# A change to a kernel

A Trainium2 kernel in raw Bass. Each change is traced through the code before it is run; then its result is given, and at the end why.

## The inputs

From the reference program:

~~~python
D_MODEL = 1024
BATCH = 1
SEQ = 512
DEPTH = 1
D_MIX = D_MODEL
GLA_HEADS = 4
GLA_DV = D_MIX // 2 // GLA_HEADS
GLA_DK = GLA_DV // 2
GLA_LOWRANK = 16
GLA_TAU = 16.0
GLA_CHUNK = 64
SWA_HEADS = 8
SWA_KV_HEADS = 2
SWA_HD = (D_MIX - GLA_HEADS * GLA_DV) // SWA_HEADS
SWA_WINDOW = 128
D_FF = 2816
CONV_K = 3
EPS = 1e-6
GLA_Q = GLA_HEADS * GLA_DK
GLA_K = GLA_HEADS * GLA_DK
GLA_V = GLA_HEADS * GLA_DV
GLA_R = GLA_HEADS * GLA_DV
SWA_Q = SWA_HEADS * SWA_HD
SWA_K = SWA_KV_HEADS * SWA_HD
SWA_V = SWA_KV_HEADS * SWA_HD
SPLITS = (GLA_Q, GLA_K, GLA_V, GLA_R, GLA_LOWRANK, SWA_Q, SWA_K, SWA_V)
P_IN = sum(SPLITS)
DEPTH_2 = 2
N_MIXERS = 3
HEAD_DIM = 64
BLOCK = 128
D_FF_2 = 4 * D_MODEL
A_HEADS = D_MODEL // HEAD_DIM
A_GROUPS = ((128, 1, 6), (512, 4, 5), (2048, 16, 5))
B_HEADS = D_MODEL // (2 * HEAD_DIM)
C_HEADS = D_MODEL // HEAD_DIM
C_KV_HEADS = 4
C_GROUP = C_HEADS // C_KV_HEADS
GRID_W = 64
ROPE_THETA = 10000.0
AXIS_ROPE_DIM = HEAD_DIM // 2
def setup_inputs(seed=0):
    out = dict(first_inputs(seed))
    for name, value in second_inputs(seed + 1).items():
        if name != "x":
            out[name + "_2"] = value
    return out
def setup_inputs(seed=0):
    import zlib
    import numpy as np
    out = dict(_drawn_inputs(seed))
    spreads = {}
    factors = {'mix_norm': 3.506,
     'b_alpha': 3.941,
     'gla_norm': 7.061,
     'q_norm': 8.0,
     'k_norm': 8.0,
     'sinks': 17.351,
     'ffn_norm': 4.826,
     'conv_b': 4.433,
     'norm_mix_g_2': 5.208,
     'norm_final_g_2': 8.303,
     'b_lambda_2': 4.96,
     'b_subln_g_2': 64.0,
     'norm_mlp_g_2': 8.0}
    for name, (base, spread) in spreads.items():
        noise = np.random.default_rng([zlib.crc32(name.encode()), seed]).standard_normal(out[name].shape)
        drawn = base * np.exp(spread * noise) if base else spread * noise
        out[name] = __import__('jax').numpy.asarray(drawn.astype(out[name].dtype))
    for name, factor in factors.items():
        out[name] = (out[name] * factor).astype(out[name].dtype)
    return out
~~~

## The kernel

This version passes the check below. Parts that the changes do not touch are left out, as marked.

~~~python
import math
from contextlib import ExitStack
import numpy as np
import concourse.bass as bass
from concourse import mybir
F32 = mybir.dt.float32
F32R = mybir.dt.float32r
ALU = mybir.AluOpType
ACT = mybir.ActivationFunctionType
P = 128
S = 512
D = 1024
KD = D // P
NQ = S // P
# ... lines 15 to 30 left out
N_IN = 18
# ... lines 32 to 34 left out
T_OUT = T_IN + N_IN
# ... lines 36 to 59 left out
for _name, _w in [("ident", P), ("flip", P), ("mean_d", P), ("mean_128", P), ("mean_64", P), ("gla_mask", P), ("reset", S)]:
# ... lines 61 to 64 left out
def program(nc, x_in, params, consts, sel, buckets, swa_table, weights, tables, out):
    with ExitStack() as ctx:
        def sb(name, shape, dt=F32):
            return ctx.enter_context(nc.sbuf_tensor(name, shape, dt))
        def sem(name):
            return ctx.enter_context(nc.semaphore(name))
        x = sb("x", [P, KD, S])
        xn_hi = sb("xn_hi", [P, KD, S], F32R)
        xn_lo = sb("xn_lo", [P, KD, S], F32R)
        ff_hi = sb("ff_hi", [P, KD, S], F32R)
        ff_lo = sb("ff_lo", [P, KD, S], F32R)
# ... lines 76 to 87 stand in the diff
        rstd_h = sb("rstd_h", [P, S])
        mx = sb("mx", [P, 2, 8])
        nm = sb("nm", [P, 2, 8])
        sm = sb("sm", [P, 2, 8])
        rc = sb("rc", [P, 2, 8])
        es = sb("es", [P, 2, 8])
        lse_nm = sb("lse_nm", [P, PAIRS, 8])
# ... lines 95 to 100 stand in the diff
        G = banks[0:2]
        SC = banks[2:4]
        TR = banks[4:6]
        OB = banks[6]
        MB = banks[7]
        def pcol(name, a=0, b=None):
            s, e = _cols[name]
            return par[:, s + a:(e if b is None else s + b)]
# ... lines 109 to 119 left out
        evac = [sem(f"evac{i}") for i in range(2)]
# ... lines 121 to 136 left out
        swn_sq, swn_ss, swn_done = sem("swn_sq"), sem("swn_ss"), sem("swn_done")
        swv_t, swv_done = sem("swv_t"), sem("swv_done")
        swa_hi, swa_lo = sem("swa_hi"), sem("swa_lo")
# ... lines 140 to 146 stand in the diff
                                                      sem("post_hi"), sem("post_lo"))
        scaled_out, final_ready, final_pool = sem("scaled_out"), sem("final_ready"), sem("final_pool")
        sel_in = sem("sel_in")
# ... lines 150 to 155 stand in the diff
        at = {"dve": 0, "act": 0, "pe": 0}
        def link(key, eng, ins):
            at[key] += 1
            ins.then_inc(chains[key], 1)
            eng.wait_ge(chains[key], at[key])
        class Core:
            def __init__(self, n, pairs_out, ranges):
                self.n = n
                self.lse_kept = sem(f"{n}_lse")
                self.vt_done = sem(f"{n}_vt")
                self.v_ready = sem(f"{n}_v")
                self.scored = sem(f"{n}_scored")
# ... lines 168 to 174 stand in the diff
                self.copied = sem(f"{n}_copied")
                self.o_done = sem(f"{n}_o")
# ... lines 177 to 180 left out
        def qkv_tile(l, p, u, j):
            i = 3 * u + j
            if isinstance(p, int):
                return T_QKV[l] // 2 + (3 * p + j) // 2, i % 2
            return T_QKV[l] // 2 + 3 * p[0] + i // 2, i % 2
# ... lines 186 to 188 left out
        att = [Core("dil", 2, lambda p, n: (max(0, n - 1), min(NQ, n + 2)) if near(p) else (n, n + 1)),
# ... lines 190 to 192 left out
        kd_tok = [v.rearrange("p (t f) -> p t f", t=NQ) for v in (flat_bias[:, 6 * S:7 * S], z[:, Z_SV])]
        gv_tok = flat_bias[:, 2 * S:6 * S].rearrange("p (h t f) -> p h t f", h=GH, t=NQ)
        swa_bias = flat_bias[:, 0:2 * S].rearrange("p (a h s) -> p a h s", a=2, h=2)
        state = prob[:].rearrange("p a b s -> p (a b s)").rearrange("p (j c f) -> p j c f", j=2, c=NCH)
        gla_bank = [OB, MB, TR[0], TR[1]]
        gla_rstd = [qkv[:, i // 2, 2 * (i % 2)] for i in range(GH)]
        bucket = flat_bias[0:32, 0:2560]
        table_sb = prob[0:16].rearrange("p a b s -> p a (b s)")
        swa_pT = v_tok[:, 1]
        acc = tmp[:, 2]
        eps_col = small[:, 96:97]
# ... lines 204 to 212 stand in the diff
        GROUPS = [(0, 6), (6, 11), (11, 16)]
        GATES = [0, 3, 5, 6]
        gate_bank = [SC[0], SC[1], TR[0], TR[1]]
# ... lines 216 to 219 left out
        def _(sp):
# ... lines 221 to 232 left out
            def bias_load(core, table, p, q_, used):
                if used is not None:
                    sp.wait_ge(core.maxed, used)
                if core is swa:
                    sp.dma_start(swa_bias[:, q_], table[p]).then_inc(bias_in[q_], 16)
                elif core is att[0] and not near(p):
                    sp.dma_start(bias[:, q_, :, 3 * P:4 * P], toeplitz(tables[2], p)).then_inc(bias_in[q_], 16)
                else:
                    sp.dma_start(bias[:, q_], toeplitz(table, p)).then_inc(bias_in[q_], 16)
            sp.dma_start(par[:], params).then_inc(par_in, 16)
            for i, (a, b) in enumerate(X_PARTS):
# ... lines 244 to 285 left out
        def _(pool):
            def split_lo(m, p_, first=False):
# ... lines 288 to 290 left out
                nc.gpsimd.tensor_tensor(w_lo[:, p_], stage[:, p_], w_hi[:, p_].bitcast(F32),
                                        ALU.subtract).then_inc(lo_ready, 1)
# ... lines 293 to 302 left out
        def _(pe):
            def tile(m, p_, hi, lo, nk=KD, ready=None, late=None, between=None):
                pe.wait_ge(hi_ready, 2 * m + p_ + 1)
                if not (isinstance(m, int) and m == 0):
                    pe.wait_ge(evac[p_], m)
# ... lines 308 to 335 left out
            def part(t, hi, lo, ks, first=False, last=False):
                m, p_ = t // 2, t % 2
                if first:
                    pe.wait_ge(hi_ready, t + 1)
                    pe.wait_ge(lo_ready, t + 1)
                    pe.wait_ge(evac[p_], m)
# ... lines 342 to 350 left out
            def tiles(t0, t1, hi, lo, nk=KD, ready=None, n=None):
                if ready is not None:
                    tile(t0 // 2, 0, hi, lo, nk, ready)
                    if n is not None:
# ... lines 355 to 371 left out
            def scores(c, p, q_, n, qT, kT):
                a, b = c.ranges(p, n)
                for h in range(2):
# ... lines 375 to 382 stand in the diff
                    i = c.halves_out * n + h
                    pe.wait_ge(c.scaled, 4 * c.halves_out * p + i + 1)
                    if not (isinstance(p, int) and p == 0 and i < 2):
                        pe.wait_ge(c.copied, 4 * c.halves_out * p + i - 1)
                    for j in range(b - a):
                        mm = pe.transpose(TR[i % 2][:, j * P:(j + 1) * P], prob[:, n % 2, h, j * P:(j + 1) * P],
                                          ident if c is swa else ccol("flip"))
                    mm.then_inc(c.turned, 1)
            def values(c, p, v, pt):
# ... lines 392 to 394 left out
                if c is att[0]:
# ... lines 396 to 406 left out
            def swa_values(p, n):
# ... lines 408 to 411 left out
                for h in range(2):
                    for j in range(b - a):
                        mm = pe.matmul(OB[:, n * P:(n + 1) * P], v_tok[:, 0, h, a + j], swa_pT[:, n % 2, 2 * h + j],
                                       start=(h == 0 and j == 0), stop=(h == 1 and j == b - a - 1))
                mm.then_inc(swa.pv_done, 1)
            def token_major(p, n):
                h = 4 * (p - 2) + n
                if 0 <= h < GH + 2:
                    if h < GH:
                        t = Z_GV + h
                        pe.wait_ge(evac[t % 2], t // 2 + 1)
                        src = z[:, t]
                    else:
                        pe.wait_ge(gla_keys, 6)
                        src = qkv[:, h - GH, 2]
# ... lines 427 to 431 left out
            def swa_norm(i):
# ... lines 433 to 435 left out
                pe.matmul(SC[i % 2][:], ccol("mean_64"), tmp[:, i % 2], start=True, stop=True).then_inc(swn_ss, 1)
# ... lines 437 to 461 left out
            pe.wait_ge(evac[1], 1)
# ... lines 463 to 522 left out
            def mean_square(i):
# ... lines 524 to 526 left out
                pe.matmul(SC[i % 2][:], ccol("mean_128"), tmp[:, i], start=True, stop=True).then_inc(gla_ss, 1)
# ... lines 528 to 554 left out
            for l in range(2):
# ... lines 556 to 565 left out
                def v_turn(p, u, at_p):
                    m, p_ = qkv_tile(l, at_p, u, 2)
                    pe.wait_ge(evac[p_], m + 1)
# ... lines 569 to 573 left out
                def pair(p, u, nxt):
# ... lines 575 to 613 left out
                    if nxt is not None:
                        v_turn(p + 1, 1 - u, nxt)
# ... lines 616 to 627 left out
                if l == 0:
                    pe.wait_ge(grp_d, 14)
                    for n in range(NQ):
                        mm = pe.transpose(MB[0:3, n * P:(n + 1) * P], grp[:, 5, n, :], ccol("flip"))
# ... lines 632 to 634 left out
                    for i, p in enumerate(GATES):
# ... lines 636 to 651 left out
                for n in range(NF2 // KD):
# ... lines 653 to 656 left out
                        tiles(t, t + KD, xn_hi, xn_lo)
                    with pe.Fori((t + KD) // 2, (t + 2 * KD) // 2) as m:
                        for p_ in range(2):
                            tile(m, p_, ff_hi, ff_lo, late=(ff_ready, NF1 + NF2 * l + KD * (n + 1)))
            norm(6)
            spread(6)
        @block.scalar
        def _(act):
            def split_hi(m, p_, first=False):
                act.wait_ge(stage_full[p_], 16 * (m + 1))
                if not first:
                    act.wait_ge(hi_free, 2 * m + p_ - 1)
                act.activation(w_hi[:, p_], stage[:, p_], ACT.Copy).then_inc(hi_ready, 1)
            def split_x(i, k, t0, g0):
                act.wait_ge(evac[k], i + t0 // 2 + 1)
                at_k = bass.ds(2 * i + k, 1)
                xk = x[:, at_k].rearrange("p o s -> p (o s)")
                if g0 is not None:
                    act.activation(xn_hi[:, at_k].rearrange("p o s -> p (o s)"), xk, ACT.Copy,
                                   scale=par[:, bass.ds(2 * i + g0 + k, 1)]).then_inc(xh_ready, 1)
                act.activation(tmp[:, k], xk, ACT.Square).then_inc(sq_ready, 1)
                if g0 is None:
                    act.activation(z[:, at_k].rearrange("p o s -> p (o s)"), xk, ACT.Copy,
# ... lines 680 to 703 left out
            def exps(c, p, q_, n, sink=None):
                a, b = c.ranges(p, n)
                for h in range(2):
                    s = 2 * n + h
                    act.wait_ge(c.negated, 8 * p + s + 1)
                    if sink is not None:
                        act.activation(es[:, q_, s:s + 1], nm[:, q_, s:s + 1], ACT.Exp, bias=sink(h))
                    pr = prob[:, n % 2, h, 0:(b - a) * P]
                    act.activation(pr, pr, ACT.Exp, bias=nm[:, q_, s:s + 1],
                                   accum_out=sm[:, q_, s:s + 1]).then_inc(c.expd, 1)
            def copies(c, p, n, pt):
                a, b = c.ranges(p, n)
                for h in range(c.halves_out):
# ... lines 717 to 726 left out
                    act.activation(dst,
                                   TR[i % 2][:, 0:(b - a) * P].rearrange("p (k s) -> p k s", k=b - a),
                                   ACT.Copy).then_inc(c.copied, 1)
            def swa_square(i):
                t = i + 1 if i else 0
                act.wait_ge(evac[t % 2], t // 2 + 1)
# ... lines 733 to 735 left out
            for k in range(KD):
# ... lines 737 to 739 left out
                act.activation(xn_hi[:, k], x[:, k], ACT.Copy, scale=pcol("mix_norm", k, k + 1)).then_inc(xh_ready, 1)
# ... lines 741 to 745 left out
            act.activation(glr_w[:, 0], pcol("w_glr"), ACT.Copy).then_inc(glr_split, 1)
# ... lines 747 to 758 left out
            for j in range(2):
                act.activation(qkv[:, j, 1], qkv[:, j, 1], ACT.Ln, bias=1.0).then_inc(gate_log, 1)
            for i in range(5):
# ... lines 762 to 766 left out
                act.activation(rstd_h[:], SC[i % 2][:], ACT.Sqrt, bias=eps_col).then_inc(swn_r, 1)
            act.wait_ge(tables_saved, 48)
            act.wait_ge(lam_sum, 1)
            act.activation(lam_s[:, 2:4], lam_s[:, 0:2], ACT.Exp).then_inc(lam_exp, 1)
            for j in range(2):
# ... lines 772 to 775 left out
                act.activation(tmp[:, 2 + j], qkv[:, j, 0], ACT.Exp, scale=1.0 / 16).then_inc(decay_exp, 1)
                act.wait_ge(decay_diff, j + 1)
                act.activation(qkv[:, j, 2], qkv[:, j, 2], ACT.Exp, scale=1.0 / 16).then_inc(key_exp, 1)
            for p in range(4):
# ... lines 780 to 795 left out
                act.activation(ff_hi[:, GH + p], OB[:], ACT.Copy).then_inc(swa_hi, 1)
            for p_ in range(2):
                act.wait_ge(evac[p_], T_OUT // 2)
# ... lines 799 to 803 left out
            def gla_root(i):
                act.wait_ge(gla_ss, i + 1)
                link("act", act, act.activation(gla_rstd[i], SC[i % 2][:], ACT.Ln, bias=eps_col))
                act.activation(gla_rstd[i], gla_rstd[i], ACT.Exp, scale=-0.5).then_inc(gla_r, 1)
            def gla_high(i):
                act.wait_ge(gla_t, i + 1)
                act.activation(ff_hi[:, i], tmp[:, i], ACT.Copy).then_inc(gla_hi, 1)
# ... lines 811 to 824 left out
            for a, b in CHUNKS1:
                with act.Fori(0, b - a) as i:
                    f, m = i + a, i + t // 2
                    for p_ in range(2):
                        split_hi(m + 1, p_)
                        act.wait_ge(evac[p_], m + 1)
# ... lines 831 to 838 left out
                    act.activation(ff_hi[:, bass.ds(i, 1)].rearrange("p o s -> p (o s)"), tmp[:, 1],
                                   ACT.Copy).then_inc(ffh_ready, 1)
# ... lines 841 to 846 left out
            for l in range(2):
                c = att[l]
                root(2 + 2 * l)
                load_exp_and_ln()
# ... lines 851 to 856 stand in the diff
                def head_norm(p):
                    act.wait_ge(post_mm, p + 1)
                    if not (isinstance(p, int) and p == 0):
                        act.wait_ge(post_t, p)
                    act.activation(rstd_h[:], TR[0][:], ACT.Ln, bias=eps_col).then_inc(post_ln, 1)
                    act.wait_ge(post_ln, p + 1)
                    act.activation(rstd_h[:], rstd_h[:], ACT.Exp, scale=-0.5).then_inc(post_r, 1)
                def high(p):
                    act.wait_ge(post_t, p + 1)
                    act.activation(ff_hi[:, bass.ds(p, 1)].rearrange("p o s -> p (o s)"), tmp[:, 0],
                                   ACT.Copy).then_inc(post_hi, 1)
                def group_sums(g0, g1, d0):
# ... lines 869 to 872 left out
                    act.activation(lhe[:, 1, :, a:b], lhe[:, 1, :, a:b], ACT.Exp).then_inc(grp_a, 1)
                    act.wait_ge(grp_d, d0 + 4)
                    act.activation(grp[:, 1, :, g0:g1], grp[:, 1, :, g0:g1], ACT.Ln).then_inc(grp_a, 1)
                def pair(p, u, nxt):
                    exps(c, p, u, 0)
                    after = l == 1 and not (isinstance(p, int) and p == 0)
                    if after:
                        head_norm(p - 1)
# ... lines 881 to 892 stand in the diff
                        proj(nxt, 1 - u, 2)
                    if l == 0 and isinstance(p, int) and p == NEAR - 1:
                        group_sums(0, 1, 0)
                    copies(c, p, 2, pT)
                    copies(c, p, 3, pT)
                    if l == 1:
# ... lines 899 to 904 stand in the diff
                    pair(2, 0, 3)
                with act.Fori(1 - l, 3) as i:
                    pair(2 * i + 1, 1, (i + 1,))
                    pair(2 * i + 2, 0, (i + 1,))
                pair(7, 1, None)
                if l == 0:
                    group_sums(1, 3, 6)
                    act.wait_ge(grp_d, 12)
                    act.activation(grp[:, 2], grp[:, 2], ACT.Exp).then_inc(grp_a, 1)
                    for p in range(PAIRS):
                        act.wait_ge(gated, p + 1)
                        act.activation(ff_hi[:, p], tmp[:, p % 2], ACT.Copy).then_inc(gate_hi, 1)
# ... lines 917 to 921 left out
                for n in range(NF2 // KD):
                    t = T_MLP2[l] + 2 * KD * n
                    f0 = NF2 * l + KD * n
                    with act.Fori(0, KD // 2) as i:
                        for p_ in range(2):
# ... lines 927 to 929 left out
                            act.activation(tmp[:, p_], G[p_][:], ACT.Relu).then_inc(evac[p_], 1)
# ... lines 931 to 934 left out
                    if n < NF2 // KD - 1:
                        splits(t, t + KD)
                    else:
                        splits_x(t, ("mix2b", "final")[l])
            root(6)
        @block.vector
        def _(dve):
            def add_tiles(t0):
                with dve.Fori(0, KD // 2) as i:
                    for p_ in range(2):
                        dve.wait_ge(tile_done, 2 * i + t0 + p_ + 1)
                        xs = x[:, bass.ds(2 * i + p_, 1)].rearrange("p o s -> p (o s)")
                        dve.tensor_tensor(xs, xs, G[p_][:], ALU.add).then_inc(evac[p_], 1)
            def low_x(i, k, n, g0):
                at_k = bass.ds(2 * i + k, 1)
                if g0 is not None:
                    dve.wait_ge(xh_ready, 2 * i + KD * n + k + 1)
                    dve.scalar_tensor_tensor(out=xn_lo[:, at_k].rearrange("p o s -> p (o s)"),
# ... lines 953 to 955 left out
                                             op0=ALU.mult, op1=ALU.subtract).then_inc(xn_ready, 1)
# ... lines 957 to 960 left out
            def add_tiles_x(t0, n, name):
                dve.memset(acc, 0.0).then_inc(acc_zero, 1)
                dve.wait_ge(acc_zero, n + 1)
                with dve.Fori(0, KD // 2) as i:
                    for p_ in range(2):
                        dve.wait_ge(tile_done, 2 * i + t0 + p_ + 1)
                        xs = x[:, bass.ds(2 * i + p_, 1)].rearrange("p o s -> p (o s)")
                        dve.tensor_tensor(xs, xs, G[p_][:], ALU.add).then_inc(evac[p_], 1)
# ... lines 969 to 975 left out
            def maxima(c, p, q_, n, sink=None):
# ... lines 977 to 980 left out
                for h in range(2):
                    s = 2 * n + h
                    dve.wait_ge(c.scored, 8 * p + s + 1)
                    if not (isinstance(p, int) and p == 0 and n < 2):
                        dve.wait_ge(c.turned, ho * (4 * p + n - 2) + min(h, ho - 1) + 1)
                    dve.memset(small[:, 104 + 8 * q_ + s:105 + 8 * q_ + s], 0.0)
                    add = (swa_bias[:, p % 2, h, off - 2 * P:off - 2 * P + w] if c is swa else
                           bias[:, q_, h, off:off + w])
                    dve.tensor_tensor_reduce(out=prob[:, n % 2, h, 0:w], in0=SC[h][:, 0:w], in1=add, scale=1.0, scalar=-3e38,
                                             op0=ALU.add, op1=ALU.max,
                                             accum_out=mx[:, q_, s:s + 1]).then_inc(c.maxed, 1)
# ... lines 992 to 999 left out
            def scale(c, p, q_, n, sink=None):
# ... lines 1001 to 1005 left out
                if sink is not None:
                    dve.tensor_tensor(sm[:, q_, s], sm[:, q_, s], es[:, q_, s], ALU.add).then_inc(c.recd, 1)
                    dve.wait_ge(c.recd, base + 1)
                dve.reciprocal(rc[:, q_, s], sm[:, q_, s]).then_inc(c.recd, 1)
                dve.wait_ge(c.recd, base + (2 if sink is not None else 1))
# ... lines 1011 to 1024 left out
            dve.memset(small[:, 96:128], EPS).then_inc(const_ready, 1)
            dve.memset(v_tok[:], 0.0).then_inc(const_ready, 1)
# ... lines 1027 to 1036 left out
            dve.tensor_tensor(glr_w[:, 1], pcol("w_glr"), glr_w[:, 0].bitcast(F32), ALU.subtract).then_inc(glr_split, 1)
# ... lines 1038 to 1051 left out
            dve.tensor_reduce(lam_s[:, 0:2], lam_prod, mybir.AxisListType.X, ALU.add).then_inc(lam_sum, 1)
            def project(t):
                dve.wait_ge(tile_done, t + 1)
                dve.tensor_tensor(z[:, t], G[t % 2][:], rstd[:], ALU.mult).then_inc(evac[t % 2], 1)
            def swa_norm(i):
# ... lines 1057 to 1060 left out
                dve.scalar_tensor_tensor(out=zi, in0=zi, scalar=g, in1=rstd_h[:], op0=ALU.mult, op1=ALU.mult).then_inc(swn_done, 1)
# ... lines 1062 to 1065 left out
            dve.tensor_tensor(qkv[0:16, 0, 2], MB[0:16], rstd[0:16], ALU.mult).then_inc(glr_read, 1)
            project(2)
            dve.wait_ge(gate_in, 1)
            for j in range(2):
                b = pcol("b_alpha", j, j + 1)
                dve.tensor_scalar(qkv[:, j, 0], TR[j][:], b, 0.0, ALU.add, ALU.min).then_inc(gate_abs, 1)
            project(3)
            for j in range(2):
                dve.wait_ge(gate_log, j + 1)
                dlink(dve.tensor_tensor(qkv[:, j, 1], qkv[:, j, 0], qkv[:, j, 1], ALU.subtract))
                dve.tensor_tensor_scan(qkv[:, j, 0], ccol("reset"), qkv[:, j, 1], 0.0, ALU.mult, ALU.add).then_inc(decay_sum, 1)
                dve.wait_ge(decay_sum, j + 1)
                v = qkv[:, j, 0].rearrange("p (c t) -> p c t", t=CHUNK)
                dve.tensor_tensor(qkv[:, j, 2].rearrange("p (c t) -> p c t", t=CHUNK),
                                  v[:, :, CHUNK - 1:CHUNK].broadcast_to([P, NCH, CHUNK]), v, ALU.subtract).then_inc(decay_diff, 1)
# ... lines 1081 to 1086 left out
            dve.tensor_copy(v_tok[:, 0, 1, :, 64:128], vt[:, :, 64:128]).then_inc(swv_done, 1)
            dve.wait_ge(tables_saved, 48)
            def keys(j):
# ... lines 1090 to 1092 left out
                dve.tensor_tensor(qkv[:, j, 1], z[:, Z_GK + j], qkv[:, j, 1], ALU.mult).then_inc(gla_keys, 1)
                dve.wait_ge(key_exp, j + 1)
                dve.tensor_tensor(qkv[:, j, 2], z[:, Z_GK + j], qkv[:, j, 2], ALU.mult).then_inc(gla_keys, 1)
# ... lines 1096 to 1101 left out
            for p in range(4):
# ... lines 1103 to 1128 left out
                dve.tensor_tensor(ff_lo[:, GH + p], OB[:], ff_hi[:, GH + p].bitcast(F32), ALU.subtract).then_inc(swa_lo, 1)
                token_major(p, 3)
            dve.wait_ge(lam_exp, 1)
# ... lines 1132 to 1151 left out
            def gla_low(i):
                dve.wait_ge(gla_hi, i + 1)
                dve.tensor_tensor(ff_lo[:, i], tmp[:, i], ff_hi[:, i].bitcast(F32), ALU.subtract).then_inc(gla_lo, 1)
# ... lines 1155 to 1164 left out
            dve.memset(v_tok[:, 1], 0.0)
# ... lines 1166 to 1168 left out
            for a, b in CHUNKS1:
                with dve.Fori(0, b - a) as i:
                    f, m = i + a, i + t // 2
                    for p_ in range(2):
# ... lines 1173 to 1175 left out
                        dve.tensor_tensor(u, G[p_][:], rstd[:], ALU.mult).then_inc(evac[p_], 1)
                        dve.wait_ge(conv_0, 2 * f + p_ + 1)
                        dve.scalar_tensor_tensor(out=tmp[:, p_, 1:S], in0=u[:, 0:S - 1], scalar=cs[1], in1=tmp[:, p_, 1:S],
                                                 op0=ALU.mult, op1=ALU.add).then_inc(conv_1, 1)
                        dve.wait_ge(conv_1, 2 * f + p_ + 1)
                        dve.scalar_tensor_tensor(out=tmp[:, p_, 2:S], in0=u[:, 0:S - 2], scalar=cs[0], in1=tmp[:, p_, 2:S],
# ... lines 1182 to 1186 left out
                    dve.tensor_tensor(ff_lo[:, bass.ds(i, 1)].rearrange("p o s -> p (o s)"), tmp[:, 1],
                                      ff_hi[:, bass.ds(i, 1)].rearrange("p o s -> p (o s)").bitcast(F32),
                                      ALU.subtract).then_inc(ff_ready, 1)
# ... lines 1190 to 1195 left out
            for l in range(2):
                c = att[l]
                dve.wait_ge(rstd_ready, 3 + 2 * l)
                def project(p, u, j):
                    m, p_ = qkv_tile(l, p, u, j)
                    dve.wait_ge(tile_done, 2 * m + p_ + 1)
                    dst = qkv[:, u, j].rearrange("p (n s) -> p n s", n=NQ)
                    order = "p (n s) -> p n s" if l == 1 or near(p) else "p (s n) -> p n s"
                    src, rs = G[p_][:].rearrange(order, n=NQ), rstd[:].rearrange(order, n=NQ)
                    if j == 0:
# ... lines 1206 to 1211 stand in the diff
                        dve.wait_ge(post_lo, p + PAIRS)
                    dve.scalar_tensor_tensor(out=tmp[:, 0], in0=OB[:], scalar=pcol("subln"), in1=rstd_h[:],
                                             op0=ALU.mult, op1=ALU.mult).then_inc(post_t, 1)
                def head_low(p):
                    dve.wait_ge(post_hi, p + 1)
                    at_p = bass.ds(p, 1)
                    dve.tensor_tensor(ff_lo[:, at_p].rearrange("p o s -> p (o s)"), tmp[:, 0],
                                      ff_hi[:, at_p].rearrange("p o s -> p (o s)").bitcast(F32),
                                      ALU.subtract).then_inc(post_lo, 1)
                def v_copy(p, u):
# ... lines 1222 to 1225 left out
                    if l == 0:
                        dve.tensor_copy(v_tok[:, u, 0, :, 0:64], vt[:, :, 0:64])
                        ins = dve.tensor_copy(v_tok[:, u, 1, :, 64:128], vt[:, :, 64:128])
                    else:
                        ins = dve.tensor_copy(v_tok[:, u, 0], vt)
                    ins.then_inc(c.v_ready, 1)
                def group_sums(g0, g1, a0):
                    ha, hb = GROUPS[g0][0], GROUPS[g1 - 1][1]
                    pa, pb = ha // 2, hb // 2
                    gs = list(enumerate(GROUPS))[g0:g1]
                    dve.wait_ge(grp_a, a0 + 1)
                    dlink(dve.tensor_tensor(lse_sm[:, pa:pb], lse_sm[:, pa:pb], lse_nm[:, pa:pb], ALU.subtract))
                    dve.tensor_copy(lhe[:, 0, :, ha:hb].rearrange("p n (q h) -> p q n h", h=2),
                                    lse_sm[:, pa:pb].rearrange("p q (n h) -> p q n h", h=2)).then_inc(grp_d, 1)
                    dve.wait_ge(grp_d, 2 * a0 + 1)
                    for g, (a, b) in gs:
                        ins = dve.tensor_reduce(grp[:, 0, :, g:g + 1].rearrange("p n o -> p (n o)"), lhe[:, 0, :, a:b],
# ... lines 1243 to 1245 left out
                    for g, (a, b) in gs:
                        ins = dve.tensor_tensor(lhe[:, 1, :, a:b], lhe[:, 0, :, a:b],
                                                grp[:, 0, :, g:g + 1].broadcast_to([P, NQ, b - a]), ALU.subtract)
                    ins.then_inc(grp_d, 1)
                    dve.wait_ge(grp_a, a0 + 2)
                    for g, (a, b) in gs:
                        ins = dve.tensor_reduce(grp[:, 1, :, g:g + 1].rearrange("p n o -> p (n o)"), lhe[:, 1, :, a:b],
# ... lines 1253 to 1255 left out
                    dlink(dve.tensor_tensor(grp[:, 1, :, g0:g1], grp[:, 1, :, g0:g1], grp[:, 0, :, g0:g1], ALU.add))
                    for g, (a, b) in gs:
                        ins = dve.tensor_scalar(grp[:, 1, :, g:g + 1], grp[:, 1, :, g:g + 1], -math.log(b - a), None, ALU.add)
                    return ins
                def pair(p, u, nxt):
# ... lines 1261 to 1266 left out
                    if nxt is not None:
                        project(nxt, 1 - u, 0)
                    maxima(c, p, u, 1)
                    scale(c, p, u, 1)
# ... lines 1271 to 1276 stand in the diff
                    scale(c, p, u, 2)
                    scale(c, p, u, 3)
                    last_near = l == 0 and isinstance(p, int) and p == NEAR - 1
                    if l == 0:
                        at_p = bass.ds(p, 1)
                        dve.tensor_copy(lse_nm[:, at_p].rearrange("p o s -> p (o s)"), nm[:, u]).then_inc(c.lse_kept, 1)
                        dve.tensor_copy(lse_sm[:, at_p].rearrange("p o s -> p (o s)"), sm[:, u]).then_inc(c.lse_kept, 1)
# ... lines 1284 to 1289 stand in the diff
                        dve.tensor_copy(near_row.rearrange("p (n s) -> p n s", n=NQ)[:, :, ::-1],
                                        SC[1][0:1].rearrange("p (s n) -> p n s", n=NQ)).then_inc(grp_row, 1)
                    if l == 0:
                        dve.wait_ge(c.o_done, p + 1)
                        o = oT[:, at_p].rearrange("p o s -> p (o s)")
# ... lines 1295 to 1299 left out
                    if last_near:
                        dve.wait_ge(grp_t, 2)
                        dve.tensor_copy(grp[:, 1, :, 0:1].rearrange("p n o -> p (n o)"), SC[0][:, 0:NQ]).then_inc(grp_d, 1)
                    if nxt is not None:
                        v_copy(p + 1, 1 - u)
                loop = {}
                def nxt_of(p, u):
# ... lines 1307 to 1312 stand in the diff
                    pair(1, 1, 2)
                    pair(2, 0, 3)
                with dve.Fori(1 - l, 3) as i:
# ... lines 1316 to 1319 left out
                if l == 0:
                    dlink(group_sums(1, 3, 3))
                    m3 = small[:, 88:92]
                    dve.tensor_reduce(m3, grp[:, 1], mybir.AxisListType.X, ALU.max).then_inc(grp_d, 1)
                    dve.wait_ge(grp_d, 11)
                    dve.tensor_tensor(grp[:, 2], grp[:, 1], m3.rearrange("p (n o) -> p n o", o=1).broadcast_to([P, NQ, 3]),
                                      ALU.subtract).then_inc(grp_d, 1)
                    dve.wait_ge(grp_a, 7)
                    s3 = small[:, 92:96]
                    dlink(dve.tensor_reduce(s3, grp[:, 2], mybir.AxisListType.X, ALU.add))
                    dve.reciprocal(s3, s3).then_inc(grp_d, 1)
                    dve.wait_ge(grp_d, 13)
                    dve.scalar_tensor_tensor(out=grp[:, 5], in0=grp[:, 2], scalar=3.0,
# ... lines 1333 to 1337 left out
                    def low(p):
                        dve.wait_ge(gate_hi, p + 1)
                        dve.tensor_tensor(ff_lo[:, p], tmp[:, p % 2], ff_hi[:, p].bitcast(F32), ALU.subtract).then_inc(post_lo, 1)
# ... lines 1341 to 1354 left out
                for n in range(NF2 // KD):
                    t = T_MLP2[l] + 2 * KD * n
                    f0 = NF2 * l + KD * n
                    def low2(i, p_):
                        dve.wait_ge(ffh_ready, 2 * i + f0 + NF1 + p_ + 1)
                        at_f = bass.ds(2 * i + p_, 1)
                        dve.tensor_tensor(ff_lo[:, at_f].rearrange("p o s -> p (o s)"), tmp[:, p_],
                                          ff_hi[:, at_f].rearrange("p o s -> p (o s)").bitcast(F32),
                                          ALU.subtract).then_inc(ff_ready, 1)
                    with dve.Fori(0, KD // 2) as i:
                        for p_ in range(2):
                            dve.wait_ge(evac[p_], i + t // 2 + 1)
# ... lines 1367 to 1373 left out
                    else:
                        add_tiles_x(t + KD, 4 + 2 * l, ("mix2b", "final")[l])
            dve.wait_ge(rstd_ready, 7)
# ... lines 1377 to 1385 stand in the diff
        n = np.abs(rel)
        nf = np.maximum(n, 1).astype(np.float32)
        large = me + (np.log(nf / np.float32(me)) / np.float32(math.log(1024 / me)) * np.float32(nb - me)).astype(np.int32)
        bucket = np.where(rel > 0, nb, 0) + np.where(n < me, n, np.minimum(large, nb - 1))
        return (bucket[None] == np.arange(32)[:, None]).astype(np.float32)
    def masks(rel):
        n = np.abs(rel)
        rows = [np.where((n % dil == 0) & (n <= win // 2), 0.0, NEG) for win, dil, nh in
                ((128, 1, 6), (512, 4, 5), (2048, 16, 5)) for _ in range(nh)]
        return np.pad(np.stack(rows), ((0, 16), (0, 0)))
    every = np.arange(1024) - (S - 1)
    own = DIL * (np.arange(256) - (P - 1))
    return np.concatenate([one_hot(every), masks(every), one_hot(own), masks(own)], axis=1).astype(np.float32)
def _swa_table():
    dist = (WIN + np.arange(P)[:, None] - np.arange(2 * P)[None]).astype(np.float32)
    rows = []
    for h in (0, 4, 1, 5, 2, 6, 3, 7):
        slope = np.float32(2.0 ** (-(h + 1)))
        rows.append(np.where((dist >= 0) & (dist < WIN), -slope * dist, np.float32(NEG)))
    return np.ascontiguousarray(np.stack(rows).reshape(4, 2, P, 2 * P).transpose(0, 2, 1, 3).astype(np.float32))
def _constants():
    c = np.zeros((P, N_CON), np.float32)
# ... lines 1408 to 1410 left out
    put("ident", np.eye(P))
    put("flip", np.eye(P)[::-1])
    put("mean_d", np.full((P, P), 1.0 / D))
    put("mean_128", np.full((P, P), 1.0 / 128))
    put("mean_64", np.kron(np.eye(2), np.full((64, 64), 1.0 / 64)))
    i = np.arange(P)
    put("gla_mask", (i[:, None] <= i[None, :]) & (i[:, None] // CHUNK == i[None, :] // CHUNK))
    put("reset", np.tile((np.arange(S) % CHUNK != 0)[None], (P, 1)))
# ... lines 1419 to 1422 left out
def _weights(i):
    w = i["w_in"][0]
    parts = np.split(w, np.cumsum([256, 256, 512, 512, 16, 512, 128])[:7], axis=1)
    gq, gk, gv, gr, _, sq, sk, sv = parts
    heads = sq.reshape(D, 8, 64)[:, [0, 4, 1, 5, 2, 6, 3, 7]].reshape(D, 512)
    seq = [_tiles(np.concatenate([sk, sv, heads, gq, gk, gv, gr], axis=1))]
# ... lines 1429 to 1437 left out
    for l, (qkv, wo) in enumerate((("a_w_qkv_2", "a_w_o_2"), ("b_w_qkv_2", "b_w_o_2"))):
# ... lines 1439 to 1493 left out
~~~

## The check

Each version is built for the chip and then run in the instruction-level simulator with its race detector on. The run must end, and the outputs must be finite and agree with the reference within bounds. A version can fail by a data race, a semaphore race, a deadlock, NaN or inf, wrong values, a read of memory that it has not written, or a refusal by the build. The simulator fills memory that was never written with NaN and refuses most reads of bytes that still belong to an earlier tile.

## Change 1, to the kernel above

~~~diff
--- before.py
+++ after.py
@@ -76,12 +76,10 @@
         stage = sb("stage", [P, 2, KD, P])
         w_hi = sb("w_hi", [P, 2, KD, P], F32R)
         w_lo = sb("w_lo", [P, 2, KD, P], F32R)
-        z = sb("z", [P, N_IN, S])
         par = sb("par", [P, N_PAR])
         con = sb("con", [P, N_CON])
         bias = sb("bias", [P, 2, 2, EXT])
         qkv = sb("qkv", [P, 2, 3, S])
-        v_tok = sb("v_tok", [P, 2, 2, NQ, P])
         prob = sb("prob", [P, 2, 2, S])
         tmp = sb("tmp", [P, 4, S])
         rstd = sb("rstd", [P, S])
@@ -95,6 +93,13 @@
         lse_sm = sb("lse_sm", [P, PAIRS, 8])
         small = sb("small", [P, 128])
         glr_w = sb("glr_w", [P, 2, KD * 32], F32R)
+        grp = sb("grp", [P, 6, NQ, 3])
+        lhe = sb("lhe", [P, 2, NQ, 16])
+        with nc.sbuf_tensor("z", [P, N_IN, S], F32) as z:
+            with nc.sbuf_tensor("v_tok", [P, 2, 2, NQ, P], F32) as v_tok:
+                pass
+        zr = sb("zr", [P, N_IN, S], F32R)
+        qk_split = zr[:, 0:8].rearrange("p (u j a) s -> p u j a s", u=2, j=2)
         oT = z[:, 0:KD, :]
         pT = z[:, KD:2 * KD, :].rearrange("p (h k) s -> p h k s", h=2)
         banks = [ctx.enter_context(nc.psum_tensor(f"bank{i}", [P, S], F32)) for i in range(8)]
@@ -140,7 +145,7 @@
         conv_0, conv_1, conv_2, silu_done, f_made = sem("conv_0"), sem("conv_1"), sem("conv_2"), sem("silu_done"), sem("f_made")
         ffh_ready, ff_ready = sem("ffh_ready"), sem("ff_ready")
         tab_mm, tab_sb, tables_saved = sem("tab_mm"), sem("tab_sb"), sem("tables_saved")
-        lam_sum, lam_exp, lam_done = sem("lam_sum"), sem("lam_exp"), sem("lam_done")
+        lam_sum, lam_exp = sem("lam_sum"), sem("lam_exp")
         grp_d, grp_a, grp_t, grp_row = sem("grp_d"), sem("grp_a"), sem("grp_t"), sem("grp_row")
         gate_mm, gated, gate_hi, post_ln = sem("gate_mm"), sem("gated"), sem("gate_hi"), sem("post_ln")
         post_sq, post_mm, post_t, post_hi, post_lo = (sem("post_sq"), sem("post_mm"), sem("post_t"),
@@ -150,6 +155,7 @@
         squared = sem("squared")
         xh_ready, xn_ready = sem("xh_ready"), sem("xn_ready")
         u_ready = sem("u_ready")
+        qk_high, qk_low = sem("qk_high"), sem("qk_low")
         chains = {"dve": sem("dve_chain"), "act": sem("act_chain"), "pe": sem("pe_chain")}
         bias_in = [sem(f"bias_in{i}") for i in range(2)]
         out_sent = sem("out_sent")
@@ -168,7 +174,6 @@
                 self.maxed = sem(f"{n}_maxed")
                 self.negated = sem(f"{n}_negated")
                 self.expd = sem(f"{n}_expd")
-                self.summed = sem(f"{n}_summed")
                 self.recd = sem(f"{n}_recd")
                 self.scaled = sem(f"{n}_scaled")
                 self.turned = sem(f"{n}_turned")
@@ -204,9 +209,6 @@
         inv_tok = small[:, 97:101]
         decay = small[:, 0:16].rearrange("p (j c) -> p j c", j=2)
         lam_s, neg_lam = small[:, 16:20], small[:, 20:21]
-        lh = small[:, 24:88].rearrange("p (n h) -> p n h", n=NQ)
-        grp = sb("grp", [P, 6, NQ, 3])
-        lhe = sb("lhe", [P, 2, NQ, 16])
         selector = z[0:3, 16:18].rearrange("p a s -> p (a s)")
         near_row = tmp[0:1, 3]
         class_sb = tmp[0:16, 3, 0:256]
@@ -375,8 +377,16 @@
                     r = slice(64 * h, 64 * h + 64)
                     if not (isinstance(p, int) and p == 0 and n == 0):
                         pe.wait_ge(c.maxed, 8 * p + 2 * n + h - 1)
-                    pe.matmul(SC[h][:, 0:(b - a) * P], qT[r, n * P:(n + 1) * P], kT[r, a * P:b * P],
-                              start=True, stop=True).then_inc(c.scored, 1)
+                    if c is att[1]:
+                        if n == 0 and h == 0:
+                            pe.wait_ge(qk_low, 2 * p + 2)
+                        for i, (qa, ka) in enumerate(((0, 0), (1, 0), (0, 1))):
+                            mm = pe.matmul(SC[h][:], qk_split[r, q_, 0, qa, n * P:(n + 1) * P], qk_split[r, q_, 1, ka],
+                                           start=(i == 0), stop=(i == 2))
+                        mm.then_inc(c.scored, 1)
+                    else:
+                        pe.matmul(SC[h][:, 0:(b - a) * P], qT[r, n * P:(n + 1) * P], kT[r, a * P:b * P],
+                                  start=True, stop=True).then_inc(c.scored, 1)
             def turn(c, p, n):
                 a, b = c.ranges(p, n)
                 for h in range(c.halves_out):
@@ -851,6 +861,11 @@
                 def proj(p, u, j):
                     m, p_ = qkv_tile(l, p, u, j)
                     split_hi(m + 1, p_)
+                def split_qk(p, u, j, at_p):
+                    if l == 1:
+                        m, p_ = qkv_tile(l, at_p, u, j)
+                        act.wait_ge(evac[p_], m + 1)
+                        act.activation(qk_split[:, u, j, 0], qkv[:, u, j], ACT.Copy).then_inc(qk_high, 1)
                 def square(p):
                     act.wait_ge(c.o_done, p + 1)
                     act.activation(tmp[:, 2], OB[:], ACT.Square).then_inc(post_sq, 1)
@@ -881,12 +896,16 @@
                     if nxt is not None:
                         proj(nxt, 1 - u, 0)
                     copies(c, p, 0, pT)
+                    if nxt is not None:
+                        split_qk(p + 1, 1 - u, 0, nxt)
                     exps(c, p, u, 1)
                     if after:
                         high(p - 1)
                     if nxt is not None:
                         proj(nxt, 1 - u, 1)
                     copies(c, p, 1, pT)
+                    if nxt is not None:
+                        split_qk(p + 1, 1 - u, 1, nxt)
                     exps(c, p, u, 2)
                     exps(c, p, u, 3)
                     if nxt is not None:
@@ -899,6 +918,8 @@
                         square(p)
                 for j in range(3):
                     proj(0, 0, j)
+                    if j < 2:
+                        split_qk(0, 0, j, 0)
                 pair(0, 0, 1)
                 if l == 0:
                     pair(1, 1, 2)
@@ -1206,6 +1227,11 @@
                         dst = dst[:, :, ::-1]
                     dve.scalar_tensor_tensor(out=dst, in0=src, scalar=(0.125 if j == 0 else 1.0), in1=rs, op0=ALU.mult,
                                              op1=ALU.mult).then_inc(evac[p_], 1)
+                def split_qk(p, u, j):
+                    if l == 1:
+                        dve.wait_ge(qk_high, 2 * p + j + 1)
+                        dve.tensor_tensor(qk_split[:, u, j, 1], qkv[:, u, j], qk_split[:, u, j, 0].bitcast(F32),
+                                          ALU.subtract).then_inc(qk_low, 1)
                 def head_out(p):
                     dve.wait_ge(post_r, p + 1)
                     if not (isinstance(p, int) and p == 0):
@@ -1271,6 +1297,7 @@
                     if after:
                         head_low(p - 1)
                     if nxt is not None:
+                        split_qk(p + 1, 1 - u, 0)
                         project(nxt, 1 - u, 1)
                     maxima(c, p, u, 2)
                     maxima(c, p, u, 3)
@@ -1284,6 +1311,7 @@
                     if last_near:
                         group_sums(0, 1, 0).then_inc(grp_d, 1)
                     if nxt is not None:
+                        split_qk(p + 1, 1 - u, 1)
                         project(nxt, 1 - u, 2)
                     if last_near:
                         dve.wait_ge(grp_t, 1)
@@ -1307,6 +1335,8 @@
                     return loop["i"] + (1 if u == 1 else 2)
                 for j in range(3):
                     project(0, 0, j)
+                    if j < 2:
+                        split_qk(0, 0, j)
                 v_copy(0, 0)
                 pair(0, 0, 1)
                 if l == 0:
@@ -1377,9 +1407,6 @@
             dve.wait_ge(scaled_out, KD)
             for k in range(OUT_DVE):
                 dve.tensor_tensor(z[:, k], z[:, k], rstd[:], ALU.mult).then_inc(final_ready, 1)
-_BLOCKED = {}
-def _toeplitz_index():
-    return np.arange(1024) - (S - 1)
 def _buckets():
     nb, me = 16, 8
     def one_hot(rel):
~~~

### Trace

1. Hunks, in the diff's order.
 - Allocations: `z` and `v_tok` leave `sb`. `grp` and `lhe` are allocated earlier. `z` and `v_tok` are opened in nested `with` blocks that close at once. `zr` (F32R, `[P, 18, 512]`) follows, and `qk_split` is a view of its slots 0 to 7.
 - Semaphores: `lam_done` and `summed` go, `qk_high` and `qk_low` come. The `lh` view goes.
 - PE `scores`: for `att[1]`, three F32R matmuls into `SC[h]` and a wait on `qk_low`.
 - ACT: `split_qk` in the prologue and in `pair`, after `copies(0)` and after `copies(1)`.
 - DVE: `split_qk` in the prologue and in `pair`, before `project(nxt, 1 - u, 1)` and before `project(nxt, 1 - u, 2)`.
 - Host side: `_BLOCKED` and `_toeplitz_index` are removed.

2. Do `z`, `v_tok` and `zr` land where intended? Let A be the allocation point. `z` takes 18·512·4 = 36864 bytes at A, and `v_tok` takes 2·2·4·128·4 = 8192 bytes at A+36864. Both scopes close, then `zr` asks for 36864 bytes. With scoped allocation it gets [A, A+36864), exactly the bytes of `z`, and ends where `v_tok` starts. `v_tok` keeps its bytes only if nothing is allocated later. The two late allocations, `grp` and `lhe`, have moved ahead of the block, and no printed `sb(` call follows `zr`. The banks are PSUM. The footprint does not grow. The Python names stay bound after the `with`. Whether the builder objects to a handle used after its scope is not shown, and the Trainium skill does not say.

3. View shape: `"p (u j a) s -> p u j a s", u=2, j=2` over 8 slots gives a=2, with slot = 4u + 2j + a. Every index used stays inside 0 to 7.

4. Who else uses slots 0 to 7 in layer 1? `oT = z[:, 0:KD]` is the same memory. The printed `oT` access in `pair` is under `if l == 0`. Layer 1's output path goes through `tmp[:, 0]` and `ff_hi`/`ff_lo`. `pT` is slots 8 to 15 and `selector` is 16 to 17. The gate stage of layer 0 consumes `oT` on DVE, and ACT waits `gated, p + 1` for every pair, so ACT's first `qk_split` write follows those reads. At the end, `split_x` with `g0 is None` writes `z[:, at_k]`. Long before that, ACT has waited on `negated` for pair 7, which DVE raises after `scored` of pair 7, the last read of `qk_split`. No overlap is left on the printed lines.

5. Producer to ACT: DVE `project` writes `qkv[:, u, j]` and increments `evac[p_]`. ACT waits `evac[p_] >= m + 1` with `m, p_ = qkv_tile(l, at_p, u, j)`. Tile numbers relative to T_QKV:
 - Pair 0, j=0: m offset 0, p_=0. j=1: offset 0, p_=1.
 - Pair 1 via nxt=1, u=1: (3+0)//2 = 1 with i=3, p_=1, so tile 3. j=1 gives offset 2, p_=0, tile 4.
 - Loop i=1, `pair(4, 0, (2,))`, next pair 5: 3·2 + 3//2 = 7, p_=1, tile 15 = 3·5. It matches.
 - Loop i=2, next pair 7 from pair 6: 3·3 + 1 = 10, p_=1, tile 21 = 3·7. It matches.

6. ACT to DVE: ACT increments `qk_high` in the order (0,0), (0,1), (1,0), and so on, so the value after (p, j) is 2p + j + 1, the very number DVE waits for. Pair 7, j=1 gives 16. `pair(7, 1, None)` adds nothing. DVE's read of its own `project` result is also covered: ACT's increment came only after the `evac` of that write, so no same-engine read after write is left unguarded.

7. DVE to PE: `qk_low` rises in the same order. PE waits `2 * p + 2` at n=0, h=0: 2 for pair 0, 10 for pair 4, 16 for pair 7. Reaching it means both lows have landed, and through DVE's waits both highs as well. `qk_high` and `qk_low` each have one incrementing engine, so no other increment can meet these waits.

8. Are halves overwritten while PE still reads them? Buffer 1-u was read by the scores of pair p-1. ACT writes it in pair p after `exps(c, p, u, 0)`, whose chain `negated` ← maxima ← `scored` covers all eight counts of pair p-1. DVE waited on those `scored` values itself. Can `project` overwrite `qkv` under ACT's read? The next write to that buffer is one pair later, after DVE has passed `qk_high` for it. Ordered.

9. Deadlock inside `pair`? `split_hi(m + 1, p_)` works two tiles ahead, so weight readiness must not be used as the argument. ACT's split 0 waits for `project(nxt, 0)`. The following `exps(1)` already needed `maxima(1)`, which DVE issues after that project, so the new wait asks for nothing extra. Split 1 precedes `exps(2)`, which needs `maxima(2)`, after `project(nxt, 1)`. In reverse, DVE's split 0 comes after `scale(1)`, which needs `exps(1)`, issued after ACT's split 0. DVE's split 1 comes after `scale(3)`, which needs `exps(3)`, after ACT's split 1. No new cycle there.

10. Deadlock at PE's `qk_low`? `scores(p+1, 0)` already waited `maxed >= 8(p+1) - 1`, so DVE has reached `maxima(3)` of pair p and passed `project(nxt, 1)`. What remains is `scale(2)`, `scale(3)` and the split, which need `exps(2)` and `exps(3)`. Those follow `copies(1)`, which needs turn 1, and `maxima(3)` already needed turn 1. PE owes nothing later in its own stream on the printed waits. PE's pair body is left out.

11. Prologue: ACT does proj 0, split 0, proj 1, split 1, proj 2, and DVE does project 0, split 0, project 1, split 1, project 2. Tiles 0 and 1 have their weights before this point. Tile 2's come from proj 0, which precedes every new wait. It advances.

12. Matmul legality and value: the stationary operand is [64, 128] and the moving one [64, 512], so the output is one full bank. `r` starts at partition 0 or 64, as before. Heads use different banks, so the two row tiles never write one bank. `start` is on the first term and `stop` on the third, with no other group open in `SC[h]`. The terms are qh·kh + ql·kh + qh·kl, and only ql·kl is dropped, the split already used for weights. Both halves are written through F32R outputs, and the DVE operand is bitcast to F32 as in `w_lo`. Does `SC[h][:]` match the old width? `maxima` reads 0:w, and a full 512 columns covers any range; layer 1's range line is left out, but a start of a=0 is implied by full attention.

13. Removed names: `lam_done`, `summed`, `lh`, `_BLOCKED` and `_toeplitz_index` appear in no other printed line. `toeplitz` is a different name. Hidden uses cannot be checked.

14. Weighing: no printed line yields a fault. The riskiest new access is PE's read of `qk_split` through bytes shared with `z`. It is closed by `pe.wait_ge(qk_low, 2 * p + 2)` and by the `l == 0` guard on `oT`. What remains is the builder's tolerance of the alias and an unseen use of a removed name. The forecast is a pass.

Verdict before the run: it passes the check (chance of passing: 85 in 100).

### Result

The version passed the check.

## Why change 1 passed

A near version failed with a data race:

~~~text
RaceCondition: Single-core race (core 0)
READ(z) without proper synchronization with prior op WRITE(qk_split) which is Activation instruction #1042, but this READ is only synchronized with Activation instructions through #1041.
Prior Instruction I-7587 : ACT Activation out=[dt.float32r@qk_split_set:[[4096, 128], [1, 512]]] in=[dt.float32@rstd_h_set:[[512, 128], [1, 512]], 0, 1, 0] func=ActivationFunctionType.Copy  update:S[lam_done]++1
Current Instruction I-10755 : DVE TensorTensor wait:S[scaled_out]>=8 out=[dt.float32@z_set:[[9216, 128], [1, 512]]] in=[dt.float32@z_set:[[9216, 128], [1, 512]], dt.float32@rstd_set:[[512, 128], [1, 512]]] op=AluOpType.mult  update:S[final_ready]++1
~~~

From that version to this one (the hunks that bear on the fault; 12 others are left out):

~~~diff
--- before.py
+++ after.py
@@ -98,7 +97,8 @@
         lhe = sb("lhe", [P, 2, NQ, 16])
         with nc.sbuf_tensor("z", [P, N_IN, S], F32) as z:
-            pass
-        qk_split = sb("qk_split", [P, 2, 2, 2, S], F32R)
-        print("ADDR", z, qk_split)
+            with nc.sbuf_tensor("v_tok", [P, 2, 2, NQ, P], F32) as v_tok:
+                pass
+        zr = sb("zr", [P, N_IN, S], F32R)
+        qk_split = zr[:, 0:8].rearrange("p (u j a) s -> p u j a s", u=2, j=2)
         oT = z[:, 0:KD, :]
         pT = z[:, KD:2 * KD, :].rearrange("p (h k) s -> p h k s", h=2)
@@ -146,5 +146,5 @@
         ffh_ready, ff_ready = sem("ffh_ready"), sem("ff_ready")
         tab_mm, tab_sb, tables_saved = sem("tab_mm"), sem("tab_sb"), sem("tables_saved")
-        lam_sum, lam_exp, lam_done = sem("lam_sum"), sem("lam_exp"), sem("lam_done")
+        lam_sum, lam_exp = sem("lam_sum"), sem("lam_exp")
         grp_d, grp_a, grp_t, grp_row = sem("grp_d"), sem("grp_a"), sem("grp_t"), sem("grp_row")
         gate_mm, gated, gate_hi, post_ln = sem("gate_mm"), sem("gated"), sem("gate_hi"), sem("post_ln")
@@ -379,6 +378,14 @@
                     if not (isinstance(p, int) and p == 0 and n == 0):
                         pe.wait_ge(c.maxed, 8 * p + 2 * n + h - 1)
-                    pe.matmul(SC[h][:, 0:(b - a) * P], qT[r, n * P:(n + 1) * P], kT[r, a * P:b * P],
-                              start=True, stop=True).then_inc(c.scored, 1)
+                    if c is att[1]:
+                        if n == 0 and h == 0:
+                            pe.wait_ge(qk_low, 2 * p + 2)
+                        for i, (qa, ka) in enumerate(((0, 0), (1, 0), (0, 1))):
+                            mm = pe.matmul(SC[h][:], qk_split[r, q_, 0, qa, n * P:(n + 1) * P], qk_split[r, q_, 1, ka],
+                                           start=(i == 0), stop=(i == 2))
+                        mm.then_inc(c.scored, 1)
+                    else:
+                        pe.matmul(SC[h][:, 0:(b - a) * P], qT[r, n * P:(n + 1) * P], kT[r, a * P:b * P],
+                                  start=True, stop=True).then_inc(c.scored, 1)
             def turn(c, p, n):
                 a, b = c.ranges(p, n)
@@ -664,7 +671,4 @@
             norm(6)
             spread(6)
-            pe.wait_ge(lam_done, 1)
-            zz = qk_split[:, 0, 0, 0]
-            pe.matmul(SC[0][:], zz[:, 0:128], zz, start=True, stop=True)
         @block.scalar
         def _(act):
@@ -858,4 +862,9 @@
                     m, p_ = qkv_tile(l, p, u, j)
                     split_hi(m + 1, p_)
+                def split_qk(p, u, j, at_p):
+                    if l == 1:
+                        m, p_ = qkv_tile(l, at_p, u, j)
+                        act.wait_ge(evac[p_], m + 1)
+                        act.activation(qk_split[:, u, j, 0], qkv[:, u, j], ACT.Copy).then_inc(qk_high, 1)
                 def square(p):
                     act.wait_ge(c.o_done, p + 1)
@@ -944,5 +959,4 @@
                         splits_x(t, ("mix2b", "final")[l])
             root(6)
-            act.activation(qk_split[:, 0, 0, 0], rstd_h[:], ACT.Copy).then_inc(lam_done, 1)
         @block.vector
         def _(dve):
~~~

`zr` takes the bytes of `z`, so `qk_split` (slots 0 to 7) shares memory with `oT` and with the final `z[:, at_k]`. The likeliest break is a `qk_split` access not ordered against those uses.

The near version has it. After `root(6)`, ACT instruction #1042 writes `qk_split[:, 0, 0, 0]` and increments only `lam_done`, on which only PE waits. DVE reads `z[:, k]` after `rstd_ready >= 7` and `scaled_out >= 8`, and the message says that it is synchronized with ACT only through #1041. `root(6)` stands directly before the stub write, so #1041 belongs to `root(6)`, not to the `scaled_out` writes. The message names that pair and shows that the detector compares bytes across the two names.

Here the stub write, its PE reader and `lam_done` are gone. The last high write is for pair 7, issued inside pair 6. Its low write follows `dve.wait_ge(qk_high, 2 * p + j + 1)`, and PE reads after `pe.wait_ge(qk_low, 2 * p + 2)`. DVE's pair 7 maxima wait on `c.scored`, and ACT's `exps` wait on `c.negated`, long before `split_x` rewrites `z`. At the start of layer 1, `act.wait_ge(gated, p + 1)` precedes the first split; the gate's `oT` reads are left out.

The rule, that a read and an earlier write of the same bytes under two names must be ordered, comes from the message.

On a chip. No chip run of this version is shown, and a pass in the simulator leaves that open.

The trace in hindsight. The forecast was right. Step 4 decided it, with steps 7 and 8: it matched the `z` uses of slots 0 to 7 against the life of `qk_split`.

Step 8 is false where it says "The next write to that buffer is one pair later": pair p projects into buffer 1-u, pair p+1 into u, so it is two pairs later. The ordering conclusion stands.

Step 4's gate reads, step 12's full width and step 10's PE pair body rest on left-out lines; step 2 left the builder's view of closed scopes open. The pass settles for the simulator that the closed-scope handles are accepted, and that no hidden use of a removed name stops the build.

To carry over. When a new buffer is laid over the bytes of an old one under another name, list every access under both names, and check that at each change from one name to the other a wait or an explicit drain orders the uses before it ahead of the uses after it, wherever one of the two writes, on each engine involved.
